# A change to a kernel

A Trainium2 kernel in raw Bass. Each change is traced through the code before it is run; then its result is given, and at the end why.

## The inputs

From the reference program:

~~~python
D_MODEL = 1024
BATCH = 1
SEQ = 2048
DEPTH = 1
RW_HEADS = 8
RW_HEAD_DIM = 64
RW_WIDTH = RW_HEADS * RW_HEAD_DIM
DECAY_LORA = 64
AAA_LORA = 64
GATE_LORA = 128
GN_EPS = 64e-5
NSA_HEADS = 8
NSA_KV_HEADS = 2
NSA_HEAD_DIM = 64
NSA_WIDTH = NSA_HEADS * NSA_HEAD_DIM
NSA_KV_WIDTH = NSA_KV_HEADS * NSA_HEAD_DIM
CMP_BLOCK = 32
CMP_STRIDE = 16
SEL_BLOCK = 64
N_SELECT = 8
WINDOW = 512
Q_BLOCK = 128
N_NSA_BRANCH = 3
FORCE_SCORE = 1e6
NEG_INF = -1e30
N_GROUPS = 4
EXPERTS_PER_GROUP = 8
N_EXPERTS = N_GROUPS * EXPERTS_PER_GROUP
TOP_K = 2
D_EXPERT = 512
ROW_BLOCK = 128
PLE_DIM = 256
NORM_EPS = 1e-6
RW_SIZES = (RW_WIDTH, RW_WIDTH, RW_WIDTH, DECAY_LORA, AAA_LORA, GATE_LORA)
REST_SIZES = (NSA_WIDTH, NSA_KV_WIDTH, NSA_KV_WIDTH, NSA_KV_WIDTH, NSA_KV_WIDTH,
              NSA_KV_WIDTH, NSA_KV_WIDTH, N_NSA_BRANCH * NSA_HEADS, D_MODEL, D_MODEL)
RW_IN = 3 * RW_WIDTH + DECAY_LORA + AAA_LORA + GATE_LORA
kernel_name = 'hybrid_rwkv7_nsa_hiermoe_block'
~~~

The reference program's inputs, by name, type and shape:

~~~text
x: float32 [1, 2048, 1024]
p: float32 [1, 1, 2048, 256]
g_mix: float32 [1, 1024]
w_in: float32 [1, 1024, 5144]
mu_shift: float32 [1, 1792]
rw_w0: float32 [1, 512]
rw_w2: float32 [1, 64, 512]
rw_a0: float32 [1, 512]
rw_a2: float32 [1, 64, 512]
rw_g2: float32 [1, 128, 512]
rw_k_k: float32 [1, 512]
rw_k_a: float32 [1, 512]
rw_r_k: float32 [1, 8, 64]
rw_ln_w: float32 [1, 512]
rw_ln_b: float32 [1, 512]
cmp_pos_k: float32 [1, 32, 64]
cmp_pos_v: float32 [1, 32, 64]
cmp_k_w1: float32 [1, 2048, 64]
cmp_k_w2: float32 [1, 64, 64]
cmp_v_w1: float32 [1, 2048, 64]
cmp_v_w2: float32 [1, 64, 64]
nsa_gate_b: float32 [1, 24]
w_up_rwkv: float32 [1, 512, 1024]
w_up_nsa: float32 [1, 512, 1024]
w_out: float32 [1, 1024, 1024]
g_ffn: float32 [1, 1024]
w_group: float32 [1, 1024, 4]
b_group: float32 [1, 4]
w_router: float32 [1, 1024, 32]
b_router: float32 [1, 32]
w_exp_gate_up: float32 [1, 32, 1024, 1024]
w_exp_down: float32 [1, 32, 512, 1024]
w_ple_proj: float32 [1, 256, 1024]
g_ple_norm: float32 [1, 1024]
g_ple_gate_in: float32 [1, 1024]
w_ple_gate: float32 [1, 1024, 1024]
g_final: float32 [1024]
~~~

## The kernel

This version passes the check below. Parts that the changes do not touch are left out, as marked.

~~~python
from contextlib import ExitStack
import math
import numpy as np
import concourse.bass as bass
from concourse import mybir
F32 = mybir.dt.float32
F32R = mybir.dt.float32r
I32 = mybir.dt.int32
ALU = mybir.AluOpType
ACT = mybir.ActivationFunctionType
AX = mybir.AxisListType
P = 128
D = 1024
S = 2048
DC = D // P
NT = S // P
# ... lines 17 to 23 left out
NSA_HEADS, KV_HEADS = 8, 2
Q_PER_KV = NSA_HEADS // KV_HEADS
# ... lines 26 to 53 left out
        self.before, self.per = self.n, per
# ... lines 55 to 58 left out
class Stage:
    def __init__(self, nc, ctx, name):
        self.nc, self.ctx, self.name, self.numbers = nc, ctx, name, []
    def sb(self, name, shape, dt=F32):
        return self.ctx.enter_context(self.nc.sbuf_tensor(f"{self.name}_{name}", shape, dt))
    def ps(self, name, shape, dt=F32):
# ... lines 65 to 69 left out
    def lasting_sem(self, name, whole):
        return whole.enter_context(self.nc.semaphore(f"{self.name}_{name}"))
# ... lines 72 to 109 left out
QCH = QT // CH
N_RW = RW_IN // P
N_COLS = Z_ROWS // P + 1
# ... lines 113 to 116 left out
class Fill:
    def __init__(self):
# ... lines 119 to 126 left out
        self.at = {job: n for n, job in enumerate(self.jobs)}
# ... lines 128 to 130 left out
        self.first, steps = [], 0
        for kind, _, _ in self.jobs:
# ... lines 133 to 140 left out
        at = self.first[lead]
        for _ in range(PREP_SLOTS):
# ... lines 143 to 145 left out
        for upto, goal in ((SLOTS * (QCH - 1) - 4, self.first[self.at[("cols", 1, N_RW)]]),
# ... lines 147 to 149 left out
            n, begin, done = upto - done, at, upto
            for s in range(n):
                end = begin + (goal - begin) * (s + 1) // n
# ... lines 153 to 155 left out
        for q in range(1, NQ):
            last = self.first[self.at[("cols", q - 1, N_COLS - 1)]]
# ... lines 158 to 163 left out
def stage_front(nc, A, Z, x_t, early):
    H = RW_HEADS
    F = Fill()
# ... lines 167 to 170 left out
    with ExitStack() as ctx:
# ... lines 172 to 207 left out
        ident = st.sb("ident", [P, P])
# ... lines 209 to 226 left out
        turned, scored, w_made, u_made, s_made, o_made = (
            st.sem(n) for n in ("turned", "scored", "w_made", "u_made", "s_made", "o_made"))
# ... lines 229 to 236 left out
        block = st.block()
        W = A["w_in"][0].rearrange("(c p) n -> p c n", p=P)
        flat = lambda t: t.rearrange("p h t -> p (h t)")
# ... lines 240 to 242 left out
        half = lambda i: slice(i * B64, (i + 1) * B64)
        by32 = lambda t: t.rearrange("p (h n) -> p h n", n=B32)
        by64 = lambda t: t.rearrange("p (h n) -> p h n", n=B64)
        def width(j):
            return N_GATE if j == GATE_TILE else P
# ... lines 248 to 263 left out
        def _(sync):
# ... lines 265 to 279 left out
            def load_z(c):
                last = F.tile_no[F.at[("cols", c // QCH, N_RW - 1)]]
# ... lines 282 to 321 left out
            def diagonal_back(c):
                sync.wait_ge(blk_w, 64 * (c + 1))
                for r in range(2):
                    own = slice(r * B16, (r + 1) * B16)
                    sync.dma_start(blk[quad(r), :, :], Z["diag"].rearrange("q h i n -> (q h) i n")[:, own, own]).then_inc(blk_in, 16)
            def inverses_out(c):
                sync.wait_ge(y16_ok, c + 1)
                sync.wait_ge(d16_in, 64 * c)
                for r in range(2):
                    own = slice(r * B16, (r + 1) * B16)
# ... lines 332 to 347 left out
            for c in range(NCH):
                if c == NCH - 3:
                    sync.wait_ge(split_ok, DC * (NQ - 1))
                    for a, n in enumerate(("k", "v")):
                        for d in range(2):
                            own = slice(d * HD, (d + 1) * HD)
# ... lines 354 to 435 left out
        def _(pe):
# ... lines 437 to 482 left out
            def lora(c):
# ... lines 484 to 486 left out
                for i in range(PAIRS):
                    own = slice(i * P, (i + 1) * P)
# ... lines 489 to 541 left out
            def diagonal(c):
                pe.wait_ge(in_ok, c + 1)
                for i in range(PAIRS):
                    for s in range(2):
                        own = slice(s * HD, (s + 1) * HD)
# ... lines 547 to 551 left out
            def chunk(c):
# ... lines 553 to 563 left out
                for i in range(PAIRS):
                    if i:
                        pe.wait_ge(m_ok, 8 * c + 2 * i)
                    for n, src in enumerate((bt, kt)):
                        for s in range(2):
                            own = slice(s * HD, (s + 1) * HD)
# ... lines 570 to 692 left out
        def _(act):
# ... lines 694 to 814 left out
            def chunk(c):
# ... lines 816 to 843 left out
                act.copy(C64[quad(1), :, 0:B32], by32(eb[quad(1), 1, 0:H * B32])).then_inc(c2_ok, 1)
# ... lines 845 to 849 left out
                act.copy(X3[half(1), :, :], by64(xb[half(1), 1, :])).then_inc(x3_ok, 1)
                slot()
                act.wait_ge(w_made, c + 1)
                act.copy(flat(Wt[:, :, :]), cb[:, 1, :]).then_inc(wt_ok, 1)
# ... lines 854 to 861 left out
                act.copy(flat(o[:, k, :, :]), xb[:, 0, :]).then_inc(o_ok, 1)
# ... lines 863 to 872 left out
        def _(dve):
            v = Chain(dve, vec)
            wide = lambda t, n: t.rearrange("p (i o) -> p i o", o=1).to_broadcast([t.shape[0], t.shape[1], n])
            per = lambda n: wide(par[:, n, :], CH)
            def low(m):
                if m >= n_tiles:
                    return
                dve.wait_ge(wh_ok, m + 1)
                cols_ = width(F.jobs[tile_at[m]][2])
                dve.tensor_tensor(w_r[:, m % 2, :, 0:cols_].bitcast(F32R), w_raw[:, m % 2, :, 0:cols_], w_h[:, m % 2, :, 0:cols_],
                                  ALU.subtract).then_inc(wr_ok, 1)
# ... lines 884 to 892 left out
            def ended(n, kind, q, j):
                if kind == "turn":
# ... lines 895 to 897 left out
                    own = slice(t * P, (t + 1) * P)
                    dve.wait_ge(turn_h, m + 1)
                    dve.tensor_tensor(hT_r[:, 4 * h:4 * h + 4, own].bitcast(F32R), by4(fb[:, n % 2, :]), hT_h[:, 4 * h:4 * h + 4, own],
                                      ALU.subtract).then_inc(turn_out, 1)
# ... lines 902 to 910 left out
            def split(q, c):
                dve.wait_ge(split_h, DC * (q - 1) + c + 1)
                dve.tensor_tensor(hT_r[:, c, :].rearrange("p (a t) -> p a t", a=QCH).bitcast(F32R), x_t[:, :, c * P:(c + 1) * P],
                                  hT_h[:, c, :].rearrange("p (a t) -> p a t", a=QCH), ALU.subtract).then_inc(split_ok, 1)
# ... lines 915 to 927 left out
            def center(c):
                dve.wait_ge(mean_made, c + 1)
                dve.tensor_tensor(flat(o[:, c % 2, :, :]), flat(o[:, c % 2, :, :]), cb[:, 0, :], ALU.subtract).then_inc(cen_ok, 1)
# ... lines 931 to 1045 left out
            def chunk(c):
# ... lines 1047 to 1051 left out
                for s in range(2):
                    own = slice(s * HD, (s + 1) * HD)
# ... lines 1054 to 1077 left out
                dve.transpose(flat(D2[:, 1, :, :]), flat(D2[:, 0, :, :])).then_inc(d1_ok, 1)
# ... lines 1079 to 1102 left out
                dve.tensor_copy(invT[half(0), :, half(1)], by64(eb[half(0), 1, :])).then_inc(inv_ok, 1)
# ... lines 1104 to 1112 left out
                dve.tensor_copy(flat(U[:, :, :]), cb[:, 0, :]).then_inc(u_ok, 1)
# ... lines 1114 to 1120 left out
                for s in range(2):
                    own = slice(s * HD, (s + 1) * HD)
                    v.mark(dve.tensor_tensor(state[own, :, :], mid[own, :, own],
                                             eb[own, 0, 0:PAIRS * HD].rearrange("p (i d) -> p i d", i=PAIRS), ALU.add))
                v.wait()
                dve.tensor_tensor(state[:, :, :], state[:, :, :], wide(dec[:, k, 1, :], HD), ALU.mult).then_inc(s_ok, 1)
# ... lines 1127 to 1139 left out
            scale_keys(NCH + 1, NCH - 1)
            affine(NCH - 1)
            add_bonus(NCH - 1)
            gated(NCH - 1)
CMP_BLOCK, CMP_STRIDE, SEL_BLOCK, N_SELECT, WINDOW = 32, 16, 64, 8, 512
N_CMP = (S - CMP_BLOCK) // CMP_STRIDE + 1
N_SEL = S // SEL_BLOCK
HIGHEST = 3e38
WIN, SEL = 0, 1
RUN = 1024
class Plan:
# ... lines 1151 to 1157 stand in the diff
                self.units.append((*pairs[n + ahead], WIN))
            self.units.append((t, g, SEL))
        self.at = {unit: u for u, unit in enumerate(self.units)}
# ... lines 1161 to 1168 stand in the diff
        self.small = self.at[WINDOW // P + 1, KV_HEADS - 1, SEL] + 1
# ... lines 1170 to 1186 stand in the diff
        later = self.n + 2 * self.FRONTS_APART
        for n in reversed(range(len(pairs))):
            t, g = pairs[n]
            u = self.at[t, g, SEL]
            later = min(self.begin[u] - (self.TABLE_STEPS if self.reused(u) else 7 if t else 6), later - self.FRONTS_APART)
            self.out_step[n] = later
        self.out_step[0] = max(self.out_step[0], 4)
        self.pe, self.act, self.dve, self.pool = {}, {}, {}, []
        put = lambda table, step, *what: table.setdefault(step, []).append(what)
        marks, pool = [], []
        for n, (t, g) in enumerate(pairs):
            out = self.out_step[n]
            marks += [(out - 10, 0, n, "scores", t, g), (out - 4, 1, n, "turn", t, g), (out, 2, n, "out", t, g)]
            marks += [(out - 9, 0.3, n, "exps", t, g), (out - 7, 0.6, n, "inverse", t, g), (out + 3, 2.5, n, "select", t, g)]
            pool += [(out - 6, 0, n, "normalise", t, g), (out - 3, 0.5, n, "add_heads", t, g), (out, 2, n, "open", t, g),
                     (out + 4, 0.7, n, "choose", t, g), (max(self.begin[self.at[t, g, SEL]] - 2, out + 4), 1, n, "bias", t, g)]
            if g == 0 and t + 2 < NT:
                pool.append((self.last[self.at[t + 2, 1, SEL]] + 1, 2, n, "take_q", t, 0))
# ... lines 1205 to 1211 stand in the diff
        self.pool = [what[3:] for what in sorted(pool)]
        self.misc = {}
        for step, _, _, kind, t, k in sorted(marks):
            if kind == "exps":
                put(self.act, step, kind, t, k)
                continue
            if kind in ("inverse", "select", "totals"):
                put(self.dve, step, kind, t, k)
                continue
            self.misc[kind, t, k] = len(self.misc)
            put(self.pe, step, kind, t, k)
            put(self.dve if kind == "scores" else self.act, step, kind, t, k)
        self.tail = 6
        for t, g in pairs:
# ... lines 1226 to 1231 stand in the diff
        t, _, b = self.units[u]
        return max(0, t - WINDOW // P) if b == WIN else 0
    def width(self, u):
        return (self.units[u][0] + 1 - self.low(u)) * P
    def home(self, u):
# ... lines 1237 to 1251 stand in the diff
        for v in range(u):
            start = self.home(v)[1]
            if self.units[v][2] == SEL and max(column, start) < min(column + self.width(u), start + self.width(v)):
# ... lines 1255 to 1261 stand in the diff
            return -1, 0
        if u >= self.small + 2:
            return f[u - 2], f[u - 1]
# ... lines 1265 to 1276 stand in the diff
def stage_nsa(nc, A, Z, shared, early):
    G, R = KV_HEADS, Q_PER_KV
    outer = ExitStack()
    with outer:
        kp = Stage(nc, outer, "at")
        k_hi, k_lo = (kp.sb(n, [P, 2, G, S]) for n in ("k_hi", "k_lo"))
        v2 = kp.sb("v2", [P, 2, NT, G, P])
        kcmp = kp.sb("kcmp", [P, P])
        vcmp = kp.sb("vcmp", [P, G, HD])
        gates = kp.sb("gates", [P, NT, N_GATE])
        ident = kp.sb("ident", [P, P])
        KINDS = ((ROW_KW, ROW_VW), (ROW_KS, ROW_VS))
        F = Plan()
# ... lines 1290 to 1296 left out
        qf = take(QF * R * P).rearrange("p (k h t) -> p k h t", k=QF, h=R)
# ... lines 1298 to 1300 left out
        q_raw = kp.sb("q_raw", [P, G, R, P])
        q_s = kp.sb("q_s", [P, 2, G, R, P])
        q_in, q_high, q_ok = (kp.lasting_sem(n, Z["whole"]) for n in ("q_in", "q_high", "q_ok"))
        qf_in = [kp.lasting_sem(f"qf_in{k}", Z["whole"]) for k in range(QF)]
        def q_rows(t, g):
            return Z["z"][ROW_Q + g * R * HD:ROW_Q + (g + 1) * R * HD, :].rearrange("(h d) s -> d h s", d=HD)[:, :, t * P:(t + 1) * P]
# ... lines 1307 to 1315 left out
        def split_q(pool, o):
# ... lines 1317 to 1319 left out
            every, rest = slice(0, P), slice(HD, P)
# ... lines 1321 to 1323 left out
            pool.tensor_tensor(whole(q_s, rest).bitcast(F32R), raw(rest), whole(q_s, rest), ALU.subtract).then_inc(q_ok, 1)
            pool.wait_ge(q_ok, o + 1)
        with ExitStack() as ctx:
# ... lines 1327 to 1344 left out
            tabs, in_g, in_w, id_ok, hid_made, pos_ok, hid_ok, out_made, out_ok, turned, v_high, v_ok, w2_clear = (
# ... lines 1346 to 1379 left out
            def _(pool):
# ... lines 1381 to 1400 left out
                for h in range(2):
                    half = slice(h * 64, h * 64 + 64)
# ... lines 1403 to 1416 left out
            def _(pe):
                def turn_v(n):
# ... lines 1419 to 1424 left out
                    ins.then_inc(turned, 1)
# ... lines 1426 to 1458 left out
            def _(act):
                def high(i):
                    br, g = i // G, i % G
                    act.wait_ge(in_k[i], 32)
                    act.copy(k_hi[:, br, g, :].bitcast(F32R), key_rows(i)).then_inc(k_high, 1)
# ... lines 1464 to 1469 left out
                for a in range(2):
                    act.copy(pos_p[:, a:a + 1], out[0:HD, POS + a:POS + a + 1]).then_inc(pos_ok, 1)
# ... lines 1472 to 1477 left out
                def values(n):
                    act.wait_ge(turned, n + 1)
# ... lines 1480 to 1495 left out
            def _(dve):
                def low(i):
                    br, g = i // G, i % G
                    dve.wait_ge(k_high, i + 1)
                    dve.tensor_tensor(k_lo[:, br, g, :].bitcast(F32R), key_rows(i), k_hi[:, br, g, :], ALU.subtract).then_inc(k_ok, 1)
                def value_rests(n):
                    dve.wait_ge(v_high, n + 1)
                    at = (slice(None), n // 4, slice(n % 4 * 4, n % 4 * 4 + 4), slice(None))
                    dve.tensor_tensor(v2[at + (slice(HD, P),)].bitcast(F32R), tp[:, n % 4, :].rearrange("p (t g d) -> p t g d", t=4, g=G),
                                      v2[at + (slice(0, HD),)], ALU.subtract).then_inc(v_ok, 1)
# ... lines 1506 to 1522 left out
        with ExitStack() as ctx:
# ... lines 1524 to 1532 left out
            UR = 8
            least, total = st.sb("least", [P, UR, 2, R]), st.sb("total", [P, UR, R])
            weight = st.sb("weight", [P, R])
            PT = 3
            p_hi, p_lo = st.sb("p_hi", [P, PT, R, P]), st.sb("p_lo", [P, PT, R, P])
            oT = st.sb("oT", [P, R, P])
            y, yT = st.sb("y", [P, Y, G, R, HD]), st.sb("yT", [P, NSA_W // P, P])
            s_bank, t_bank = st.ps("s_bank", [P, 2, RUN]), st.ps("t_bank", [P, 2, 512])
            o_bank, misc = st.ps("o_bank", [P, 512]), st.ps("misc", [P, 512])
            tabs = st.sem("tabs")
            s_made, s_read, exp_ok, turned, hi_ok, lo_ok, pv_made, ot_ok = (
                st.sem(n) for n in ("s_made", "s_read", "exp_ok", "turned", "hi_ok", "lo_ok", "pv_made", "ot_ok"))
# ... lines 1545 to 1558 left out
            flat = lambda a: a.rearrange("p h t -> p (h t)")
# ... lines 1560 to 1562 left out
            def sc_of(u):
                side, column = F.home(u)
                return (sc_even, sc_odd)[side][:, :, column:column + F.width(u)]
# ... lines 1566 to 1573 left out
            def _(pool):
# ... lines 1575 to 1582 left out
                def take_q(t):
                    pool.wait_ge(s_made, F.run_end[F.at[t + 2, G - 1, SEL]])
# ... lines 1585 to 1591 left out
                def add_heads(t, g):
# ... lines 1593 to 1596 left out
                    for h in range(2, R):
                        pool.wait_ge(added, (R - 1) * f + h - 1)
                        pool.tensor_tensor(total_p, total_p, pct[0:N_CMP, h, :], ALU.add).then_inc(added, 1)
                pv = Chain(pool, pool_vec)
                def open_y(t, g):
# ... lines 1602 to 1608 left out
                    own = y_of(t)[:, g, :, :]
                    if F.out_is_first(t, g):
                        pool.tensor_tensor(own, by_head(room_o), wide_heads(gate_of(t, g, 0)), ALU.mult).then_inc(opened, 1)
                    else:
                        pv.link(pool.tensor_tensor(by_head(room_o), by_head(room_o), wide_heads(gate_of(t, g, 0)), ALU.mult))
                        pool.tensor_tensor(own, own, by_head(room_o), ALU.add).then_inc(opened, 1)
# ... lines 1615 to 1621 left out
                def add(t, j):
                    g, b = j // 2, j % 2
                    u, own = F.at[t, g, b], y_of(t)[:, g, :, :]
# ... lines 1625 to 1627 left out
                    if b == WIN and not F.out_is_first(t, g):
                        pool.tensor_tensor(own, by_head(room_b), wide_heads(weight[:, :]), ALU.mult).then_inc(y_ok, 1)
                    else:
                        pv.link(pool.tensor_tensor(by_head(room_b), by_head(room_b), wide_heads(weight[:, :]), ALU.mult))
                        pool.tensor_tensor(own, own, by_head(room_b), ALU.add).then_inc(y_ok, 1)
                    pool.wait_ge(y_ok, u + 1)
                def bias(t, g):
                    f, keys = front_no(t, g), (t + 1) * P
                    blocks = keys // SEL_BLOCK
# ... lines 1637 to 1639 left out
                    if F.table_free(u):
                        pool.wait_ge(s_read, F.table_free(u))
                    pool.tensor_tensor(tg[:, column:column + keys].rearrange("p (n b) -> p n b", n=blocks),
                                       t_sel[:, S - t * P:S - t * P + keys].rearrange("p (n b) -> p n b", n=blocks),
                                       sel[:, f % SELS, 0:blocks].rearrange("p (n o) -> p n o", o=1).to_broadcast([P, blocks, SEL_BLOCK]),
# ... lines 1645 to 1664 left out
            def _(pe):
                def misc_free(n):
                    pe.wait_ge(misc_read, n)
                def event(kind, t, k):
                    n = F.misc[kind, t, k]
                    if kind == "scores":
                        own = slice(k * HD, (k + 1) * HD)
                        pe.wait_ge(qf_in[order(t) % QF], 32 * (order(t) // QF + 1))
                        misc_free(n)
                        for h in range(R):
                            ins = pe.matmul(misc[:, h * P:h * P + N_CMP], qf[own, order(t) % QF, h, :], kcmp[own, 0:N_CMP], start=True, stop=True)
                    if kind == "turn":
                        pe.wait_ge(pc_ok, front_no(t, k) + 1)
                        misc_free(n)
                        for h in range(R):
                            ins = pe.transpose(misc[0:N_CMP, h * P:(h + 1) * P], pc[:, h, 0:N_CMP], ident[:, :])
                    if kind == "out":
                        misc_free(n)
                        pe.wait_ge(added, (R - 1) * (front_no(t, k) + 1))
                        pe.matmul(misc[:, R * HD:R * HD + N_SEL], heads_sum[0:N_CMP, :], overlap[0:N_CMP, :], start=True, stop=True)
                        for h in range(R):
                            ins = pe.matmul(misc[:, h * HD:(h + 1) * HD], pct[0:N_CMP, h, :], vcmp[0:N_CMP, k, :], start=True, stop=True)
                    if kind == "back":
                        pe.wait_ge(ot_ok, F.at[t, k // 2, k % 2] + 1)
                        misc_free(n)
                        for h in range(R):
                            ins = pe.matmul(misc[:, h * HD:(h + 1) * HD], oT[:, h, :], pair[:, :], start=True, stop=True)
                    if kind == "turn_y":
                        pe.wait_ge(y_ok, F.at[t, G - 1, SEL] + 1)
                        misc_free(n)
                        for c in range(NSA_W // P):
                            ins = pe.transpose(misc[:, c * P:(c + 1) * P], y_of(t)[:, c // 2, 2 * (c % 2):2 * (c % 2) + 2, :]
# ... lines 1697 to 1710 stand in the diff
                    pe.wait_ge(q_ok, order(t) + 1)
                    if i >= 2:
                        pe.wait_ge(s_read, i - 1)
                    key = F.low(u) * P + at
                    for c in range(0, wide, 512):
                        size = min(512, wide - c)
                        dst = s_bank[:, i % 2, c:c + size]
                        for n, k in enumerate((k_hi, k_lo)):
                            ins = pe.matmul(dst, q_s[:, t % 2, g, h, :].bitcast(F32R),
# ... lines 1720 to 1734 stand in the diff
                        turn(n)
                    if 0 <= n - 2 < F.n:
                        weigh(n - 2)
                    for what in F.pe.get(n, ()):
                        event(*what)
                    for i, u, h, at, wide, last in F.runs_at.get(n, ()):
                        score(i, u, h, at, wide)
            @block.scalar
            def _(act):
                def event(kind, t, k):
                    f = front_no(t, k)
                    n = F.misc.get((kind, t, k))
                    if kind == "exps":
                        act.wait_ge(misc_read, F.misc["scores", t, k] + 1)
                        for h in range(R):
# ... lines 1750 to 1752 left out
                    if kind == "turn":
# ... lines 1754 to 1756 left out
                        act.copy(flat(pct[0:N_CMP, :, :]), misc[0:N_CMP, :]).then_inc(misc_read, 1)
                    if kind == "out":
                        act.wait_ge(misc_made, n + 1)
                        act.copy(room_o, misc[:, 0:R * HD + N_SEL]).then_inc(misc_read, 1)
                    if kind == "back":
                        act.wait_ge(misc_made, n + 1)
                        act.copy(room_b, misc[:, 0:R * HD]).then_inc(misc_read, 1)
                    if kind == "turn_y":
# ... lines 1765 to 1767 left out
                        act.copy(flat(yT[:, :, :]), misc[:, :]).then_inc(misc_read, 1)
# ... lines 1769 to 1771 left out
                def exp(i, u, h, at, wide):
                    act.wait_ge(s_read, i + 1)
                    sc, size = sc_of(u), at + wide
                    act.activation(sc[:, h, 0:size], sc[:, h, 0:size], ACT.Exp, scale=-1.0,
                                   bias=least[:, u % UR, 1 if at else 0, h:h + 1], accum_out=total[:, u % UR, h:h + 1]).then_inc(exp_ok, 1)
                def take_out(n, u):
                    act.wait_ge(pv_made, n - 1)
                    if u:
                        act.wait_ge(y_ok, u)
                    act.copy(flat(oT[:, :, :]), o_bank[:, :]).then_inc(ot_ok, 1)
                for n in STEPS:
                    ended = F.block[n - 2][0] if 0 <= n - 2 < F.n and n - 1 == F.first[F.block[n - 2][0] + 1] else None
# ... lines 1784 to 1800 stand in the diff
                    if ended is not None and not early:
                        take_out(n, ended)
                act.wait_ge(y_out, NT * 16)
            @block.vector
            def _(dve):
                v = Chain(dve, vec)
                def compressed_scores(n, t, g):
                    dve.wait_ge(misc_made, n + 1)
                    for h in range(R):
                        ins = dve.tensor_tensor_reduce(
                            out=pc[:, h, 0:N_CMP], in0=misc[:, h * P:h * P + N_CMP],
                            in1=t_cmp[:, P - t * (P // CMP_STRIDE):P - t * (P // CMP_STRIDE) + N_CMP],
                            scale=-SLOPES[g * R + h], scalar=HIGHEST, op0=ALU.add, op1=ALU.min, accum_out=cst[:, 0, h:h + 1])
# ... lines 1814 to 1825 left out
                def totals(t, j):
                    u = F.at[t, j // 2, j % 2]
                    dve.wait_ge(exp_ok, R * (u + 1))
                    dve.reciprocal(total[:, u % UR, :], total[:, u % UR, :]).then_inc(tot_ok, 1)
                def event(kind, t, k):
# ... lines 1831 to 1835 left out
                    if kind == "select":
                        select(t, k)
                    if kind == "totals":
                        totals(t, k)
                def mask(i, u, h, at, wide):
                    t, g, b = F.units[u]
                    dve.wait_ge(s_made, i + 1)
                    if b == SEL:
                        dve.wait_ge(tg_ok, front_no(t, g) + 1)
                        column = F.home(u)[1] + at
# ... lines 1846 to 1864 stand in the diff
                        mask(i, u, h, at, wide)
N_GROUPS, PER_GROUP = 4, 8
N_EXPERTS = N_GROUPS * PER_GROUP
D_EXPERT = 512
MAX_BLOCKS = 2 * S // P + N_EXPERTS
N_LOGITS = N_GROUPS + N_EXPERTS
FINAL = N_EXPERTS + 2
def stage_mix(nc, A, Z, keep):
    lg = keep["lg"]
    with ExitStack() as ctx:
        st = Stage(nc, ctx, "mx")
        YC = RW_W // P
        TW = 256
# ... lines 1878 to 1885 left out
        part = st.sb("part", [P, 2, TW])
# ... lines 1887 to 1890 left out
        ident, stat = st.sb("ident", [P, P]), st.sb("stat", [P, 2, 4])
# ... lines 1892 to 1900 left out
        squares, ms_ok, roots, xn_ok, turned, ht_ok, l_made, l_ok = (
            st.sem(n) for n in ("squares", "ms_ok", "roots", "xn_ok", "turned", "ht_ok", "l_made", "l_ok"))
        stored, h_out = st.sems("stored", TB), st.sem("h_out")
        block = st.block()
        tile = lambda b, t: b * TB + t
        column = lambda d: slice(d * P, (d + 1) * P)
# ... lines 1907 to 1909 left out
        def _(sync):
# ... lines 1911 to 1919 left out
            def load_gates(b, half):
                if b:
                    sync.wait_ge(ups_read, DC * (b - 1) + HALF * (half + 1))
                for n in range(2):
                    at = ROW_MERGE + n * D + half * HALF * P
                    sync.dma_start(mg[:, n, half * HALF:(half + 1) * HALF, :], Z["z"][at:at + HALF * P, b * TW:(b + 1) * TW]
                                   .rearrange("(c p) s -> p c s", p=P)).then_inc(mg_in[half], 16)
# ... lines 1927 to 1987 left out
        def _(pe):
# ... lines 1989 to 2000 left out
            def project(b, t):
                if b:
                    pe.wait_ge(out_ok, tile(b - 1, t) + 1)
                own = slice(t * P, (t + 1) * P)
                for n in range(2):
                    half = slice(n * 512, (n + 1) * 512)
# ... lines 2007 to 2014 left out
            def turn(m, half):
                pe.wait_ge(xn_ok, m + 1)
                pe.wait_ge(ht_ok, 2 * m + half)
                for c in range(HALF):
                    ins = pe.transpose(tp[:, c * P:(c + 1) * P], xn[:, (half * HALF + c) * P:(half * HALF + c + 1) * P], ident[:, :])
                ins.then_inc(turned, 1)
# ... lines 2021 to 2054 left out
        def _(act):
            def up_highs(d):
                act.wait_ge(w_in[d % RAW], 32 * (d // RAW + 1))
                act.copy(up_h[:, :, :, column(d)].bitcast(F32R), up_slot(d)).then_inc(up_high, 1)
            def wo_highs(c):
                act.wait_ge(w_in[c % RAW], 32 * (DC // RAW) + 16 * (c // RAW + 1))
                act.copy(wo_h[:, c, :].bitcast(F32R), slots[c % RAW]).then_inc(wo_high, 1)
# ... lines 2062 to 2064 left out
            def square(m):
                act.wait_ge(out_ok, m + 1)
                act.wait_ge(turned, 2 * m)
# ... lines 2068 to 2072 left out
            def take_turned(m, half):
                act.wait_ge(turned, 2 * m + half + 1)
                act.wait_ge(l_made, m)
                act.copy(hT[:, half * HALF:(half + 1) * HALF, :].rearrange("p c t -> p (c t)"), tp[:, :]).then_inc(ht_ok, 1)
# ... lines 2077 to 2105 left out
        def _(dve):
            v = Chain(dve, vec)
            def up_rests(d):
                dve.wait_ge(up_high, d + 1)
                dve.tensor_tensor(up[:, :, :, column(d)].bitcast(F32R), up_slot(d), up_h[:, :, :, column(d)],
                                  ALU.subtract).then_inc(up_ok, 1)
            def wo_rests(c):
                dve.wait_ge(wo_high, c + 1)
                dve.tensor_tensor(wo[:, c, :].bitcast(F32R), slots[c % RAW], wo_h[:, c, :], ALU.subtract).then_inc(wo_ok, 1)
# ... lines 2115 to 2122 left out
            def mix(b, d):
# ... lines 2124 to 2132 left out
                split(v, part[:, 0, :], mixed_h[:, d, :], mixed[:, d, :]).then_inc(mixed_ok, 1)
# ... lines 2134 to 2186 left out
def stage_route(nc, A, Z, keep, wx):
# ... lines 2188 to 2190 left out
    with ExitStack() as ctx:
# ... lines 2192 to 2194 left out
        gmax, gsum, g_at, m1, m2, at, ratio, total = (small(n) for n in ("gmax", "gsum", "g_at", "m1", "m2", "at", "ratio", "total"))
# ... lines 2196 to 2204 left out
        ident = wx["ident"]
# ... lines 2206 to 2209 left out
        CHUNK = NT // 4
# ... lines 2211 to 2213 left out
        block = st.block()
# ... lines 2215 to 2223 left out
        def _(pool):
# ... lines 2225 to 2239 left out
            half = slice(0, DC // 2)
# ... lines 2241 to 2244 left out
        def _(pe):
            pe.wait_ge(init, 6)
            pe.wait_ge(hots_ok, 1)
            flat = both[:, :, :].rearrange("p e t -> p (e t)")
# ... lines 2249 to 2258 left out
        def _(act):
# ... lines 2260 to 2264 left out
            for h in range(2):
                half = slice(h * DC // 2, (h + 1) * DC // 2)
                act.copy(gate_w[:, 0, half, :].bitcast(F32R), raw[:, 0, :].rearrange("p (c n) -> p c n", c=DC)[:, half, :]).then_inc(high_ok, 1)
        @block.vector
        def _(dve):
# ... lines 2270 to 2272 left out
            wide = lambda t, n: t.to_broadcast([P, NT, n])
# ... lines 2274 to 2281 left out
            groups = lg[:, :, 0:N_GROUPS]
# ... lines 2283 to 2314 left out
            flat = lambda t: t[:, :, :].rearrange("p e t -> p (e t)")
# ... lines 2316 to 2337 left out
            for n in range(2):
                for k in range(NT // CHUNK):
                    own = slice(k * CHUNK, (k + 1) * CHUNK)
# ... lines 2341 to 2358 left out
def stage_experts(nc, A, Z, keep, wx, last):
    ends = keep["ends"]
    with ExitStack() as ctx:
        st = Stage(nc, ctx, "ex")
        FC = D_EXPERT // P
        PART = DC * D_EXPERT
# ... lines 2365 to 2375 left out
        ident = wx["ident"]
        tp, gu, tph, yps = st.ps("tp", [P, 2, 512]), st.ps("gu", [P, 2, 512]), st.ps("tph", [P, 512]), st.ps("yps", [P, 2, 512])
        zeros_ok, z_out = st.sem("zeros_ok"), st.sem("z_out")
        idx_ok, x_in, turned, xh_ok, xt_ok, gate_made, up_made = (
# ... lines 2380 to 2382 left out
        block = st.block()
# ... lines 2384 to 2386 left out
        def part(p, k):
# ... lines 2388 to 2396 left out
        def blocks(eng, e, body):
# ... lines 2398 to 2405 left out
        def _(sync):
# ... lines 2407 to 2430 left out
            for p in (GATE, UP):
                sync.wait_ge(parts_ok, 3 * N_EXPERTS + p + 1)
                own = slice(p * DC // 2, (p + 1) * DC // 2)
# ... lines 2434 to 2505 left out
        def _(act):
            def high(i, k, p):
                act.wait_ge(raw_in[p], (2 * i + k + 1) * 16)
                for h in range(2):
                    half = slice(h * PART // 2, (h + 1) * PART // 2)
# ... lines 2511 to 2548 left out
        def _(dve):
            def rest(i, k, p):
                e = 2 * i + k
                for h in range(2):
                    half = slice(h * PART // 2, (h + 1) * PART // 2)
# ... lines 2554 to 2587 left out
def final_weights(last):
    flat = last["raw"][:, :, :].rearrange("p k n -> p (k n)")
    cut = lambda a, n: flat[:, a * D:(a + n) * D].rearrange("p (c n) -> p c n", n=D)
    return cut(0, DC), cut(DC, PLE // P), flat[:, (DC + 2) * D:(DC + 3) * D], flat[:, (DC + 3) * D:(DC + 4) * D]
def stage_moe(nc, A, Z):
    with ExitStack() as ctx:
# ... lines 2594 to 2597 left out
        with ExitStack() as kept:
            ks = Stage(nc, kept, "wk")
            raw, g_in = ks.sb("raw", [P, 3, DC * D_EXPERT]), ks.sb("g_in", [P, DC])
            last = dict(raw=raw, g_in=g_in, raw_in=[ks.lasting_sem(f"last_in{k}", Z["whole"]) for k in range(3)])
# ... lines 2602 to 2609 left out
def stage_final(nc, A, Z, keep, last):
    out_row, weight = keep["out_row"], keep["weight"]
    with ExitStack() as ctx:
# ... lines 2613 to 2628 left out
        total, mean, root, inv = (st.sb(n, [P, 2, 3]) for n in ("total", "mean", "root", "inv"))
        ident, warm = st.sb("ident", [P, P]), st.sb("warm", [P, 2])
# ... lines 2631 to 2637 left out
        xn_ok, turned, xth_ok, xt_ok, p_turned, pth_ok, pt_ok = (
            st.sem(n) for n in ("xn_ok", "turned", "xth_ok", "xt_ok", "p_turned", "pth_ok", "pt_ok"))
        e_made, e_ok, half_made, sig_ok = (st.sem(n) for n in ("e_made", "e_ok", "half_made", "sig_ok"))
        block = st.block()
        SLOTS_ = range(-2, NT + 1)
        has = lambda t: 0 <= t < NT
        halves = lambda a: a.rearrange("p (n c) -> p n c", n=2)
# ... lines 2645 to 2687 left out
        def _(pe):
# ... lines 2689 to 2702 left out
            def embed(t):
# ... lines 2704 to 2707 left out
                for n in range(2):
                    half = slice(n * 512, (n + 1) * 512)
# ... lines 2710 to 2713 left out
            def gate(t, n):
# ... lines 2715 to 2717 left out
                half = slice(n * 512, (n + 1) * 512)
# ... lines 2719 to 2805 left out
        def _(dve):
            v = Chain(dve, vec)
            def low(c):
                dve.wait_ge(wh_ok, c + 2)
                if c < 0:
                    dve.tensor_tensor(w_p[:, :, :].bitcast(F32R), proj_raw, w_ph[:, :, :], ALU.subtract).then_inc(w_ok, 1)
                    return
                dve.scalar_tensor_tensor(out=w_g[:, c, :].bitcast(F32R), in0=gate_raw[:, c, :], scalar=g_in[:, c:c + 1],
                                         in1=w_gh[:, c, :], op0=ALU.mult, op1=ALU.subtract).then_inc(w_ok, 1)
# ... lines 2815 to 2887 left out
def build_program(nc, A, out):
    Z = {n: nc.dram_tensor(f"s_{n}", shape, dt).ap() for n, (shape, dt) in _SCRATCH.items()}
    Z["y"] = out
    with ExitStack() as whole, nc.semaphore("passed") as passed, \
# ... lines 2892 to 2915 left out
~~~

## The check

Each version is built for the chip and then run in the instruction-level simulator with its race detector on. The run must end, and the outputs must be finite and agree with the reference within bounds. A version can fail by a data race, a semaphore race, a deadlock, NaN or inf, wrong values, a read of memory that it has not written, or a refusal by the build. The simulator fills memory that was never written with NaN and refuses most reads of bytes that still belong to an earlier tile. The race detector takes semaphore waits and drains, with what follows from them, as order. Queue order serves between TensorE's matmuls and transposes, except in the row-tile case below; on another engine it does not order a compute instruction's write after an earlier compute instruction's read, whatever the distance. It also counts as data races, when nothing orders them, two engines on one PSUM bank and 32-partition quadrant, reads included; two matmuls from different row tiles of one tiling mode into one bank and quadrant; and two Pool instructions in which different Q7 cores both read or both write the same 16 partitions, the cores being counted from each operand's start partition. A wait on an engine's compute instruction covers its earlier compute instructions. Most reads of SBUF or PSUM bytes last written under another tensor's name are refused, padding included.

## Change 1, to the kernel above

~~~diff
--- before.py
+++ after.py
@@ -1151,7 +1151,7 @@
     Y_RING, FRONTS_APART, TABLE_STEPS, TURN_BEHIND, TURN_LATER = 3, 7, 8, 5, 1
     def __init__(self):
         pairs = [(t, g) for t in reversed(range(NT)) for g in range(KV_HEADS)]
-        ahead = 2
+        ahead = 1
         self.units = [(t, g, WIN) for t, g in pairs[:ahead]]
         for n, (t, g) in enumerate(pairs):
             if n + ahead < len(pairs):
@@ -1161,8 +1161,11 @@
         self.first, self.block = [], []
         for u, (t, g, b) in enumerate(self.units):
             self.first.append(len(self.block))
-            for kb in range(self.low(u), t + 1):
-                self.block.append((u, kb))
+            if self.in_halves(u):
+                for heads in ((0, 1), (2, 3)):
+                    self.block += [(u, heads, tuple(range(kb, min(kb + 2, t + 1)))) for kb in range(0, t + 1, 2)]
+            else:
+                self.block += [(u, tuple(range(Q_PER_KV)), (kb,)) for kb in range(self.low(u), t + 1)]
         self.n = len(self.block)
         self.first.append(self.n)
         f = self.first
@@ -1170,17 +1173,23 @@
         self.runs_at, self.run_end, self.begin, self.last = {}, [], [], []
         total = 0
         for u in range(len(self.units)):
-            width = self.width(u)
-            runs = [(h, at, min(RUN, width - at)) for at in range(0, width, RUN) for h in range(Q_PER_KV)]
-            begin, end = self.place_of_runs(u)
-            if u:
-                begin = max(begin, self.last[u - 1])
-            for i, (h, at, wide) in enumerate(runs):
-                step = max(begin + i * max(end - begin, 1) // len(runs), self.taken(u, at, wide) - 1)
-                self.runs_at.setdefault(step, []).append((total, u, h, at, wide, at + wide == width))
-                if i == 0:
-                    self.begin.append(step)
-                total += 1
+            width, halves = self.width(u), self.in_halves(u)
+            if halves:
+                runs = [(h, at, min(RUN, width - at)) for h in range(Q_PER_KV) for at in range(0, width, RUN)]
+                groups = [runs[:len(runs) // 2], runs[len(runs) // 2:]]
+            else:
+                groups = [[(h, at, min(RUN, width - at)) for at in range(0, width, RUN) for h in range(Q_PER_KV)]]
+            for part, runs in enumerate(groups):
+                begin, end = self.place_of_half(u, part) if halves else self.place_of_runs(u)
+                if u:
+                    begin = max(begin, step if part else self.last[u - 1])
+                for i, (h, at, wide) in enumerate(runs):
+                    step = max(begin + i * max(end - begin, 1) // len(runs), self.taken(u, h, at, wide) - 1)
+                    assert step < self.needed(u, h)
+                    self.runs_at.setdefault(step, []).append((total, u, h, at, wide, at + wide == width))
+                    if i == part == 0:
+                        self.begin.append(step)
+                    total += 1
             self.last.append(step)
             self.run_end.append(total)
         self.out_step = [0] * len(pairs)
@@ -1205,7 +1214,7 @@
         self.lead = -min(m[0] for m in marks)
         for u, (t, g, b) in enumerate(self.units):
             marks.append((f[u + 1] + 2, 3, u, "back", t, 2 * g + b))
-            marks.append((f[u] + 1, 3.5, u, "totals", t, 2 * g + b))
+            marks.append((self.needed(u, Q_PER_KV - 1) + 1, 3.5, u, "totals", t, 2 * g + b))
             pool.append((f[u + 1] + 2, 3, u, "add", t, 2 * g + b))
         for t in range(NT):
             marks.append((f[self.at[t, 1, SEL] + 1] + (self.TURN_BEHIND if t >= self.TURN_LATER else 3 if t else 4), 4, NT - t, "turn_y", t, 0))
@@ -1226,6 +1235,9 @@
             before = [v for v in range(t + 1, NT) if self.y_home(v) == self.y_home(t)]
             if before:
                 assert self.misc["turn_y", before[0], 0] < min(self.misc["out", t, g], self.misc["back", t, 2 * g + WIN])
+    def columns(self, n):
+        _, heads, kbs = self.block[n]
+        return len(heads) * len(kbs) * P
     def y_home(self, t):
         return t % self.Y_RING if t >= RUN // P else (1, 4, 3, 2, 0, 1, 4, 3)[t]
     def low(self, u):
@@ -1237,15 +1249,23 @@
         t, _, b = self.units[u]
         if u >= self.small:
             return ((0, 0), (1, 2 * (WINDOW + P)), (1, WINDOW + P), (1, 0))[(u - self.small) % 4]
-        return u % 2, RUN * (u // 2 % 2) if b == SEL and t < RUN // P else 0
-    def taken(self, u, at, wide):
+        return 1 if b == SEL else 0, RUN * (u // 2 % 2) if b == SEL and t < RUN // P else 0
+    def in_halves(self, u):
+        t, _, b = self.units[u]
+        return b == SEL and t >= RUN // P
+    def half(self, u):
+        return (self.units[u][0] + 2) // 2
+    def needed(self, u, h):
+        return self.first[u] + (h // 2 * self.half(u) if self.in_halves(u) else 0)
+    def taken(self, u, h, at, wide):
         side, column = self.home(u)
         need = 0
         for v in range(u):
             other, start = self.home(v)
             end = min(column + at + wide, start + self.width(v))
             if other == side and max(column + at, start) < end:
-                need = max(need, self.first[v] + (end - start + P - 1) // P)
+                blocks = (end - start + P - 1) // P
+                need = max(need, self.needed(v, h) + ((blocks + 1) // 2 if self.in_halves(v) else blocks))
         return need
     def table_free(self, u):
         column, ends = self.home(u)[1], [0]
@@ -1255,7 +1275,12 @@
                 ends.append(self.run_end[v])
         return max(ends)
     def reused(self, u):
-        return 5 <= u < len(self.units) and self.units[u][2] == self.units[u - 2][2] == SEL and self.units[u][0] >= RUN // P
+        return 4 <= u < len(self.units) and self.in_halves(u)
+    def place_of_half(self, u, part):
+        f = self.first
+        if not self.reused(u):
+            return (f[u] - 2, f[u] + 3) if part else (f[u - 1] + 1, f[u] - 2)
+        return (f[u - 1], f[u] + 3) if part else (f[u - 2] + self.half(u - 2), f[u - 1])
     def place_of_runs(self, u):
         f = self.first
         if u == 0:
@@ -1265,12 +1290,10 @@
         if u >= self.small:
             half = (f[self.small] + f[self.small - 1]) // 2
             return (f[u - 1], half) if u == self.small else (half, f[u - 1])
-        if self.reused(u):
-            return f[u - 2] + RUN // P - 1, f[u] - 2
-        if self.reused(u + 1):
-            return f[u - 1], min(f[u] - 2, f[u - 1] + RUN // P - 1)
+        if self.in_halves(u - 1):
+            return f[u - 1] + 3, f[u - 1] + self.half(u - 1)
         if u > self.at[RUN // P, KV_HEADS - 1, SEL]:
-            return (f[u - 1], (2 * f[u] + f[u - 1]) // 3) if u % 2 == 0 else (self.last[u - 1] + 1, f[u] - 2)
+            return (f[u - 1], (2 * f[u] + f[u - 1]) // 3) if self.units[u][2] == WIN else (self.last[u - 1] + 1, f[u] - 2)
         return f[u - 1], f[u] - 2
     def out_is_first(self, t, g):
         return self.misc["out", t, g] < self.misc["back", t, 2 * g + WIN]
@@ -1697,14 +1720,14 @@
                                                .rearrange("p h d -> p (h d)"), ident[:, :])
                     ins.then_inc(misc_made, 1)
                 def turn(n):
-                    u, kb = F.block[n]
-                    if n == F.first[u]:
-                        pe.wait_ge(exp_ok, R * (u + 1))
+                    u, heads, kbs = F.block[n]
+                    if n == F.needed(u, heads[0]):
+                        pe.wait_ge(exp_ok, R * u + heads[-1] + 1)
                     if n >= 2:
                         pe.wait_ge(lo_ok, n - 1)
-                    at = (kb - F.low(u)) * P
-                    for h in range(R):
-                        ins = pe.transpose(t_bank[:, n % 2, h * P:(h + 1) * P], sc_of(u)[:, h, at:at + P], ident[:, :])
+                    for i, (kb, h) in enumerate((kb, h) for kb in kbs for h in heads):
+                        at = (kb - F.low(u)) * P
+                        ins = pe.transpose(t_bank[:, n % 2, i * P:(i + 1) * P], sc_of(u)[:, h, at:at + P], ident[:, :])
                     ins.then_inc(turned, 1)
                 def score(i, u, h, at, wide):
                     t, g, b = F.units[u]
@@ -1720,15 +1743,17 @@
                                             k[:, b, g, key + c:key + c + size].bitcast(F32R), start=n == 0, stop=n == 1)
                     ins.then_inc(s_made, 1)
                 def weigh(n):
-                    u, kb = F.block[n]
+                    u, heads, kbs = F.block[n]
                     t, g, b = F.units[u]
-                    first, last = n == F.first[u], n + 1 == F.first[u + 1]
                     pe.wait_ge(lo_ok, n + 1)
-                    if first and u:
+                    if n == F.first[u] and u:
                         pe.wait_ge(ot_ok, u)
-                    for p in (p_hi, p_lo):
-                        ins = pe.matmul(o_bank[:, :], v2[:, b, kb, g, :].bitcast(F32R), flat(p[:, n % PT, :, :]).bitcast(F32R),
-                                        start=first and p is p_hi, stop=last and p is p_lo)
+                    wide = len(heads) * P
+                    for j, kb in enumerate(kbs):
+                        for p in (p_hi, p_lo):
+                            ins = pe.matmul(o_bank[:, heads[0] * P:heads[0] * P + wide], v2[:, b, kb, g, :].bitcast(F32R),
+                                            flat(p[:, n % PT, :, :])[:, j * wide:(j + 1) * wide].bitcast(F32R),
+                                            start=kb == F.low(u) and p is p_hi, stop=kb == t and p is p_lo)
                     ins.then_inc(pv_made, 1)
                 for n in STEPS:
                     if 0 <= n < F.n:
@@ -1784,17 +1809,18 @@
                     early = ended is not None and n > F.first[ended] + 2
                     done = [run for run in F.runs_at.get(n - 1, ()) if run[5]]
                     for i, u, h, at, wide, last in done:
-                        if F.first[u] == n:
+                        if F.needed(u, h) == n:
                             exp(i, u, h, at, wide)
                     if 0 <= n < F.n:
                         act.wait_ge(turned, n + 1)
                         if n >= PT:
                             act.wait_ge(pv_made, n - PT + 1)
-                        act.copy(flat(p_hi[:, n % PT, :, :]).bitcast(F32R), t_bank[:, n % 2, :]).then_inc(hi_ok, 1)
+                        own = slice(0, F.columns(n))
+                        act.copy(flat(p_hi[:, n % PT, :, :])[:, own].bitcast(F32R), t_bank[:, n % 2, own]).then_inc(hi_ok, 1)
                     if early:
                         take_out(n, ended)
                     for i, u, h, at, wide, last in done:
-                        if F.first[u] != n:
+                        if F.needed(u, h) != n:
                             exp(i, u, h, at, wide)
                     for what in F.act.get(n, ()):
                         event(*what)
@@ -1846,19 +1872,20 @@
                         table = tg[:, column:column + wide]
                     else:
                         table = t_win[:, WK - wide:WK]
-                    if F.taken(u, at, wide):
-                        dve.wait_ge(turned, F.taken(u, at, wide))
+                    if F.taken(u, h, at, wide):
+                        dve.wait_ge(turned, F.taken(u, h, at, wide))
                     slot = least[:, u % UR, 1 if at else 0, h:h + 1]
                     if at:
-                        dve.wait_ge(s_read, i - R + 1)
+                        dve.wait_ge(s_read, i if F.in_halves(u) else i - R + 1)
                     dve.tensor_tensor_reduce(out=sc_of(u)[:, h, at:at + wide], in0=s_bank[:, i % 2, 0:wide], in1=table,
                                              scale=-SLOPES[g * R + h], scalar=least[:, u % UR, 0, h:h + 1] if at else HIGHEST,
                                              op0=ALU.add, op1=ALU.min, accum_out=slot).then_inc(s_read, 1)
                 for n in STEPS:
                     if 0 <= n < F.n:
                         dve.wait_ge(hi_ok, n + 1)
-                        dve.tensor_tensor(flat(p_lo[:, n % PT, :, :]).bitcast(F32R), t_bank[:, n % 2, :], flat(p_hi[:, n % PT, :, :]),
-                                          ALU.subtract).then_inc(lo_ok, 1)
+                        own = slice(0, F.columns(n))
+                        dve.tensor_tensor(flat(p_lo[:, n % PT, :, :])[:, own].bitcast(F32R), t_bank[:, n % 2, own],
+                                          flat(p_hi[:, n % PT, :, :])[:, own], ALU.subtract).then_inc(lo_ok, 1)
                     for what in F.dve.get(n, ()):
                         event(*what)
                     for i, u, h, at, wide, last in F.runs_at.get(n, ()):
~~~

### Trace

1. The hunks in order.
   - `ahead = 1`: order of `units`, so parity of u.
   - `block` entries become (u, heads, kbs); SEL units with t >= 8 go in two head pairs, two key blocks each.
   - Run placement: per-half groups, `taken` with h, an assert, and `begin` from part 0.
   - "totals" moves to `needed(u, 3) + 1`.
   - `home` by kind, `in_halves`, `half`, `needed`, `taken`, `reused`, `place_of_half`, `place_of_runs`: these decide sc_even/sc_odd columns and steps; `columns` decides how many columns ACT and DVE copy.
   - PE `turn`: exp_ok threshold, t_bank columns. PE `weigh`: o_bank column halves, start/stop flags.
   - ACT: order of exps, partial copy to p_hi. DVE: `turned` and `s_read` thresholds, partial p_lo.

2. Unit order. The list is W(15,0), W(15,1), S(15,0), W(14,0), S(15,1), and so on, so SEL units up to u=62 are even and u=63 is also SEL. A WIN unit at t=15 covers kb 11..15, 5 blocks. S(15,0) has half = 17//2 = 8, 16 blocks. So first = 0, 5, 10, 26, 31.

3. Block contents. For heads (0,1), kbs (0,1), `turn` writes columns 0..511 in order kb0h0, kb0h1, kb1h0, kb1h1. `weigh` reads `j*wide:(j+1)*wide` with wide = 256: the same order. At t=14 the final pair is kb 14 alone, so `columns` = 256, and ACT and DVE touch only those; the stale half is not read.

4. Does the second head pair's start flag harm o_bank? Heads (2,3) start at kb=0 in columns 256..511, after heads (0,1) stopped at kb=t. The Trainium skill's page on PSUM says `first_mm` clears bits over the whole 2 KiB bank, not data. The first group has no matmul left, so its sums stand. The overwrite against ACT's read is guarded by `ot_ok` at n = first[u]. Closed.

5. Exp order. At n = needed(u,0), PE waits exp_ok >= 4u+2; at needed(u,2), 4u+4. Runs go head by head, and exps are issued on each head's last run, in head order. For run at=1024 the preceding run is the same head's at=0, so `s_read >= i` covers `least[..., 0, h]`. Holds.

6. Steps of the first units. u=0: place (-1, 0), all four runs at -1. u=1: both WIN units now share side 0 column 0, so taken = 0+5 = 5, place (0, 3), step max(.., 4) = 4 for all four; 4 < needed 5, so the assert holds. DVE waits turned >= 5, which PE's turn(4) gives before the scores of step 4. Fine, merely tight.

7. u=2 is SEL and not reused (4 <= 2 is false). Part 0 place is (f[1]+1, f[2]-2) = (6, 8). With last[1] = 4, begin = 6, so the steps are 6, 6, 7, 7. Part 1: (8, 13) gives 8, 9, 10, 11. begin[2] = 6.

8. A middle trip, u=4: reused, part 0 (f[2]+8, f[3]) = (18, 26) gives 18, 20, 22, 24; part 1 (26, 34) gives 26, 28, 30, 32. taken for head 0 is 10+8 = 18, for head 2 it is 26; both met. needed is 31 and 39. The table for u=4 waits for run_end[2], whose last run is at step 11. Closed.

9. A late trip: u=34, S(7,0), column 1024, overlaps u=32's width 1152 by one block. taken-1 = f32+4 for heads 0,1 and f32+9 for heads 2,3; steps f32+5, +7, +9, +11 against needed f32+15. The assert holds. u=47 at column 640 needs f44+6 = f45 and begins at f45.

10. Are the fronts early enough for the earlier SEL unit? `out_step` for pair 1: begin[4] - TABLE_STEPS = 18-8 = 10 (later pairs are far off). For pair 0: min(6-7, 10-7) = -1, then the unchanged line `self.out_step[0] = max(self.out_step[0], 4)` lifts it to 4. Its marks are then: "out" at 4, "select" at out+3 = 7, Pool "choose" keyed 8, Pool "bias" at max(6-2, 4+4) = 8.

11. Who reads that table, and when? DVE at step n does the lo subtraction, then `F.dve.get(n)`, then the masks of `runs_at[n]`. At step 6 it meets run 8, (u=2, h=0, at=0), and `mask` does `dve.wait_ge(tg_ok, front_no(t, g) + 1)` for SEL. The table for (15,0) is the first, so the wait is for its bias. "select" for (15,0) is on this same DVE stream at step 7, behind the wait.

12. Can the bias run without that select? `bias` reads `sel[:, f % SELS, 0:blocks]`, the block choice. The bodies of `select` and `choose` and the increment of tg_ok are left out; the printed schedule puts select, choose and bias in that order, and a per-query block choice has to come from them. DVE waits for Pool's bias, Pool for a result DVE has not issued. The Trainium skill's page on the tensor engine's neighbours describes VectorE's queue as strict FIFO, so step 7 cannot overtake step 6.

13. Does the old schedule show the margin? With ahead = 2, the first SEL unit was u=3, place (f[2], f[3]-2) = (10, 13), begin 10. Select at 7 and bias at 8 came before the mask at 10. The new begin of 6 falls below the fixed floor by one step for select and two for bias.

14. Consequence: DVE never issues lo(7), lo_ok stays at 7, PE stops at weigh(7) on lo_ok >= 8 at the latest, and ACT runs dry behind it. Nothing else increments tg_ok.

15. Weighing: the block layout, bank flags, exp thresholds and column reuse come out consistent, and no printed assert trips on the traced trips. The step-6 mask against the step-7 select is fixed in program order and met on every schedule. The forecast is a deadlock; the remaining doubt lies in the unprinted bodies of `select`, `choose` and the end of `bias`.

Verdict before the run: it deadlocks (chance of passing: 8 in 100).

### Result

The version failed with a data race.

~~~text
RaceCondition: Single-core race (core 0)
WRITE(aq_pc) without proper synchronization with prior op WRITE(aq_pc) which is Pool instruction #576, but this WRITE is only synchronized with Pool instructions through #573.
Prior Instruction I-17187 :  PL TensorTensor wait:S[aq_inv_ok]>=1 out=[dt.float32@aq_pc_set:[[512, 128], [128, 4], [1, 127]]] in=[dt.float32@aq_pc_set:[[512, 128], [128, 4], [1, 127]], dt.float32@aq_cst_set+8:[[12, 128], [1, 4], [0, 127]]] op=AluOpType.mult  update:S[aq_pc_ok]++1
Current Instruction I-27688 : DVE TENSOR_TENSOR_REDUCE_ADD_MIN wait:S[aq_misc_made]>=2 out=[dt.float32@aq_pc_set:[[512, 128], [1, 127]], dt.float32@aq_cst_set:[[12, 128], [1, 1]]] in=[dt.float32@aq_misc_set:[[512, 128], [1, 127]], dt.float32@sh_shared_set+3720:[[4096, 128], [1, 127]], 300000000000000000000000000000000000000, -0.03125] isa_opcode=174 verify=True op_name=TENSOR_TENSOR_REDUCE_ADD_MIN rd1_en=True subdim=0 shape=CustomDveShape.TTSS imm2=0.0 row=1 perf_max=0 stateful=False 
~~~

## Trying a fix

The message sets Pool's `pc` write for the first front (aq_inv_ok >= 1) against DVE's `compressed_scores` (aq_misc_made >= 2) and finds Pool synchronized only through #573, not #576. The required order would come through PE: "turn" waits `pc_ok`, then later PE work raises `misc_made`. With `begin[2]` at 6, pair 0 wants step min(6 - 7, 10 - 7) = -1, but the floor lifts it to 4. Pair 1 is at 10, six apart instead of `FRONTS_APART` = 7. At step 0 pair 1's "scores" (key 0) sorts before pair 0's "turn" (key 1). `ahead = 1` exposed the floor. A repair in the schedule must number the first front's turn before the second's scores, which that spacing does, and put select before the step-6 mask, or the trace's predicted deadlock follows. Dropping the floor supplies both; moving pair 1 later supplies only the first.

~~~diff
--- before.py
+++ after.py
@@ -1200,5 +1200,4 @@
             later = min(self.begin[u] - (self.TABLE_STEPS if self.reused(u) else 7 if t else 6), later - self.FRONTS_APART)
             self.out_step[n] = later
-        self.out_step[0] = max(self.out_step[0], 4)
         self.pe, self.act, self.dve, self.pool = {}, {}, {}, []
         put = lambda table, step, *what: table.setdefault(step, []).append(what)
~~~

Pair 0 now has scores at -11, turn at -5, out at -1, select at 2 and bias at 4. Its turn precedes pair 1's scores at 0, and the table is ready before the mask at 6. `lead` grows from 6 to 11; the left-out `STEPS` likely starts at `-F.lead`. The floor may have served some unprinted purpose, and later head-pair work may hide a second fault, though its traced waits and asserts hold. Chance of passing: 77 in 100.

The patched version passed the check.

The run confirms that dropping the floor closes the race and that the build accepts the new schedule; the patched version was not run on a chip. It cures the fault, since the first front's turn is now numbered before the second's scores. It gives up the floor, which starts the first front five steps earlier. The deadlock was never run alone, and the range of `STEPS` was a guess at a left-out line.

## Why change 1 failed

The rule is the check's: accesses of two engines to the same memory, at least one of them a write, need an order. Before the change `out_step[0]` was 4 and `out_step[1]` at least 22-8 = 14, so the floor left enough room. A chip is harmed too: the engines are unsynchronised without semaphores, and PE issues the transpose of (15,0) only after the scores of (15,1), whose DVE results go into the same `pc`.

The trace in hindsight. Step 10 had both numbers, 10 for pair 1 and 4 for pair 0, but listed pair 0's marks from "out" onward. It did not compare the gap with `FRONTS_APART`, and no step visited `pc` as a buffer shared by the fronts.

Steps 11 to 14 describe a second, likely fault: the mask at step 6 waits on a table whose select is at step 7. It was not reached, since the race comes first, at step 0. The patched version puts select at 2 and bias at 4, ahead of that mask, so it does not have this fault.

Step 15 wrongly made the deadlock the forecast, and its list of consistent parts did not include the order of the fronts. Step 12 names its source loosely; the strict FIFO statement is on the tensor engine page.

To carry over. When a change moves the begin steps in a static schedule, recompute every clamped step and its distance to the next front, then sort the marks of both fronts that share a single buffer such as `pc`, checking that the earlier front's last use is ordered before the later front's first write.
